# A change to a kernel

A Trainium2 kernel in Tile. Each change is traced through the code before it is run; then its result is given, and at the end why.

## The inputs

From the reference program:

~~~python
D_MODEL = 1024
BATCH = 1
SEQ = 512
DEPTH = 1
N_META = 16
BLOCK = 128
MLA_HEADS = 8
QK_NOPE = 64
QK_ROPE = 32
V_HEAD = 64
Q_LORA = 256
KV_LORA = 128
ROPE_THETA = 10000.0
MLA_WIDTH = MLA_HEADS * V_HEAD
CONV_CH = 512
CONV_K = 31
CONV_WIDTH = CONV_CH
MIX_WIDTH = MLA_WIDTH + CONV_WIDTH
IN_COLS = 2 * CONV_CH + Q_LORA + KV_LORA + QK_ROPE
N_KEYS = 128
N_EXPERTS = N_KEYS * N_KEYS
PEER_HEADS = 8
PEER_DK = 128
PEER_DK_HALF = PEER_DK // 2
PEER_TOPK = 16
PEER_CHUNK = 128
NORM_EPS = 1e-6
DEPTH_2 = 2
N_A_LAYERS = DEPTH_2 // 2
N_B_LAYERS = DEPTH_2 - N_A_LAYERS
CONV_WIDTH_2 = 3
FFN_HIDDEN = -(-8 * D_MODEL // (3 * 256)) * 256
N_HEADS = 16
N_KV_GROUPS = 4
HEADS_PER_GROUP = N_HEADS // N_KV_GROUPS
HEAD_DIM = 64
L_CMP = 32
D_CMP = 16
L_SLC = 64
N_SEL = 16
WINDOW = 512
CMP_HIDDEN = 256
Q_BLOCK = 64
N_KV_SETS = 6
RMS_EPS = 1e-5
NEG_INF = -1e30
FORCE_BONUS = 1e4
_drawn_inputs = setup_inputs
def setup_inputs(seed=0):
    out = dict(first_inputs(seed))
    for name, value in second_inputs(seed + 1).items():
        if name != "x":
            out[name + "_2"] = value
    return out
def setup_inputs(seed=0):
    import zlib
    import numpy as np
    out = dict(_drawn_inputs(seed))
    spreads = {}
    factors = {'g_q': 3.397,
     'b_conv_ln': 3.054,
     'g_out_attn': 3.25,
     'g_out_conv': 3.24,
     'g_ffn_norm': 7.147,
     'kv_norm_2': 8.0,
     'cmp_pe_k_2': 22.827,
     'cmp_pe_v_2': 60.604,
     'b_norm_2': 8.0,
     'f_norm_2': 3.506}
    for name, (base, spread) in spreads.items():
        noise = np.random.default_rng([zlib.crc32(name.encode()), seed]).standard_normal(out[name].shape)
        drawn = base * np.exp(spread * noise) if base else spread * noise
        out[name] = __import__('jax').numpy.asarray(drawn.astype(out[name].dtype))
    for name, factor in factors.items():
        out[name] = (out[name] * factor).astype(out[name].dtype)
    return out
~~~

## The kernel

This version passes the check below. Parts that the changes do not touch are left out, as marked.

~~~python
import math
from contextlib import ExitStack
import numpy as np
import concourse.bass as bass
import concourse.tile as tile
from concourse import mybir
F32 = mybir.dt.float32
F32R = mybir.dt.float32r
F16 = mybir.dt.float16
U32 = mybir.dt.uint32
AF = mybir.ActivationFunctionType
OP = mybir.AluOpType
AX = mybir.AxisListType
PSUM = bass.MemoryType.PSUM
D = 1024
T = 512
M0 = 16
TP = T + M0
# ... lines 19 to 23 left out
def _cols_layout():
    pos = 0
    for name, n in (("g_mix", 8), ("g_ffn", 8), ("g_final", 8), ("a_norm", 8), ("kv_norm", 8), ("b_norm", 8),
# ... lines 27 to 37 left out
NB = 1
ND = 1
CN = 1
N0 = 31
N1 = 24
# ... lines 43 to 49 stand in the diff
TD = T - sum(n for n, _ in GROUPS)
NSB = TD // SUB
# ... lines 52 to 57 stand in the diff
VP = 1
PF = 5
PA = (0, 1, 3, 4, 5)
GV = (1, 2, 4, 6)
class Stream:
    def __init__(self, nc, raw, rtag, split, htag, ltag, pieces, la_load, la_split, width=1024):
        self.nc, self.raw, self.rtag, self.sp, self.htag, self.ltag = nc, raw, rtag, split, htag, ltag
# ... lines 65 to 68 left out
    def pump(self, load_to, split_to):
        nc = self.nc
        while self.nload < min(load_to + 1, len(self.pieces)):
            src = self.pieces[self.nload]
            n = src.shape[-1]
            t = self.raw.tile([128, self.width], F32, name=self.rtag)
            nc.sync.dma_start(t[:, :n], src)
            self.r[self.nload] = (t, n)
            self.nload += 1
        while self.nsplit < min(split_to + 1, len(self.pieces)):
# ... lines 79 to 81 left out
            nc.scalar.copy(hi[:, :n], t[:, :n])
            eng = nc.gpsimd if self.nsplit in self.on_pool else nc.vector
            eng.tensor_tensor(lo[:, :n], t[:, :n], hi[:, :n].bitcast(F32), op=OP.subtract)
            self.hl[self.nsplit] = (hi, lo, t)
            self.nsplit += 1
    def get(self):
        p = self.pos
        self.pump(max(p, self.nload - 1), p)
        self.pos += 1
        self.pump(p + self.la_load, p + self.la_split)
        return self.hl.pop(p)
def build(tc, A, out, upto=99, tap=None):
    nc = tc.nc
    V, S, PE, GP = nc.vector, nc.scalar, nc.tensor, nc.gpsimd
    ctx = ExitStack()
    with ctx:
        ctx.enter_context(tc.manual_schedule())
        _body(tc, nc, V, S, PE, GP, A, out, upto, tap, ctx)
def _body(tc, nc, V, S, PE, GP, A, out, upto, tap, ctx):
    def pool(stack, name, bufs=1, **kw):
        if kw.get("space") != bass.MemoryType.DRAM:
            kw.setdefault("reuse_waits", "tile")
        return stack.enter_context(tc.tile_pool(name=name, bufs=bufs, **kw))
    cst = pool(ctx, "cst")
    wraw = pool(ctx, "wraw", 3)
    wsp = pool(ctx, "wsp", 2)
    xp = pool(ctx, "xp")
    sm = pool(ctx, "sm", 2)
# ... lines 110 to 116 stand in the diff
    def psum_set(kind):
        pstack[0].close()
        pstack[0] = ExitStack()
        psums.clear()
        for tag, banks, bufs in PSUM_SETS[kind]:
            psums[tag] = (pool(pstack[0], f"ps_{kind}_{tag}", bufs, space=PSUM), banks)
# ... lines 123 to 125 left out
    psum_set("gemm")
# ... lines 127 to 144 left out
    fresh = [c for f0, _, f1 in runs for c in f0 + f1]
    on_pool = set()
    for n, c in enumerate(ahead + fresh):
# ... lines 148 to 170 left out
    ws = Stream(nc, wraw, "wr", wsp, "wh", "wl", pieces, 2, 1)
    ws.on_pool = on_pool
# ... lines 173 to 175 left out
    ws.pump(0, -1)
    for k in range(8):
        nc.sync.dma_start(hT[:, k], A["hT"][:, k])
    ws.pump(1, -1)
# ... lines 180 to 186 left out
    def col(name, i=0):
        p, n = COLS[name]
        return cols[:, p + i:p + i + 1]
    def r32(ap):
        return ap.bitcast(F32)
    def split(hi, lo, src, g):
        if g is None:
            S.copy(hi, src)
            V.tensor_tensor(lo, src, r32(hi), op=OP.subtract)
        else:
            S.activation(hi, src, AF.Copy, scale=g)
            V.scalar_tensor_tensor(lo, src, g, r32(hi), op0=OP.mult, op1=OP.subtract)
    def mm3(ps, w, wc, xh, xl, first, last):
        wh, wl = w[0][:, wc:wc + 128], w[1][:, wc:wc + 128]
        PE.matmul(ps, lhsT=wh, rhs=xh, start=first, stop=False)
        PE.matmul(ps, lhsT=wh, rhs=xl, start=False, stop=False)
        PE.matmul(ps, lhsT=wl, rhs=xh, start=False, stop=last)
    def gemm(w, xh, xl, kc=8, c0=0):
        ps = bank()
        for k in range(kc):
            mm3(ps, w, c0 + k * 128, xh[:, k], xl[:, k], k == 0, k == kc - 1)
        return ps
# ... lines 209 to 212 left out
    class Norm:
# ... lines 214 to 216 left out
        def add(self, src, g=1.0):
            if self.first:
                S.activation(self.acc[:, :self.n], src, AF.Square, scale=g)
# ... lines 220 to 222 left out
            S.activation(sq[:, :self.n], src, AF.Square, scale=g)
# ... lines 224 to 227 left out
        def rows_mm(self, ps=None):
            self.ps = bank() if ps is None else ps
            for i, sl, m in self.blocks():
                PE.matmul(self.ps[:m, i:i + 1], lhsT=self.acc[:, sl], rhs=ones[:, 0:1], start=True, stop=True)
        def rows_fin(self, dim, e):
            sd = sm.tile([128, 5], F32, name="sd4")
            r = sm.tile([128, 5], F32, name="r4")
# ... lines 235 to 241 left out
        def spread(self, r, name="rq", ps=None, own=None):
            ps = bank() if ps is None else ps
            dg = sm.tile([128, TP], F32, name="sq")
            for i, sl, m in self.blocks():
                V.tensor_scalar(dg[:m, sl], ident[:m, :m], r[:m, i:i + 1], None, op0=OP.mult)
            rb = (own or sm).tile([128, TP], F32, name=name, bufs=1)
            PE.matmul(ps[:, :T], lhsT=ones, rhs=dg[:, :T], start=True, stop=True)
            S.copy(rb[:, :T], ps[:, :T])
            if self.n > T:
                m = self.n - T
                ps = bank()
                PE.matmul(ps[:, :m], lhsT=ones[:m], rhs=dg[:m, T:], start=True, stop=True)
                S.copy(rb[:, T:], ps[:, :m])
            return rb[:, :self.n]
        def rows(self, dim, e):
            self.rows_mm()
            return self.rows_fin(dim, e)
        def finish(self, dim, e, name="rB", own=None):
            return self.spread(self.rows(dim, e), name, own=own)
    def xtile(p, h="xh", l="xl", n=8, c=T, bufs=None):
# ... lines 262 to 273 left out
    with ExitStack() as st:
# ... lines 275 to 288 left out
        xh, xl = xtile(xp, c=TP)
        nrm = Norm(TP)
# ... lines 291 to 401 left out
        def get():
            w = ws.get()
            tick()
            return w
        pb = gemm_tp(ws.get(), 8, xh, xl)
        pa = gemm_tp(ws.get(), 8, xh, xl)
        rB = nrm.finish(D, 0)
# ... lines 409 to 421 left out
        ps = gemm_tp(get(), 8, xh, xl)
        nq.rows_mm()
        ckv = wka.tile([128, TP], F32, name="ckv")
        V.tensor_tensor(h2(ckv), halves(ps), h2(rB), op=OP.mult)
# ... lines 426 to 428 left out
        ps = gemm_tp(get(), 8, xh, xl)
# ... lines 430 to 437 left out
        pb = gemm_tp(get(), 8, xh, xl)
# ... lines 439 to 445 left out
        V.tensor_tensor(kr1, kr1, kr2, op=OP.add)
# ... lines 447 to 485 left out
        ps = bank()
# ... lines 487 to 492 left out
        NK = [min(128 * (i + 2), TP) for i in range(4)]
        PO = [sum(NK[:i]) for i in range(4)]
        QT = [512, 512, 384, 256, 128]
        TO = [sum(QT[:j]) for j in range(5)]
        Pb = [wkb.tile([128, sum(NK)], F32, name=f"P{z}") for z in range(3)]
# ... lines 498 to 501 left out
        ob = {}
        na = Norm(T)
        def rest():
            for j in (0,):
# ... lines 506 to 514 left out
                for k in range(0, 8, 2):
# ... lines 516 to 519 left out
                    yield
        def at_s(h):
            P = Pb[h % 3]
# ... lines 523 to 534 left out
            yield
            for i in range(4):
                L = M0 + 128 * (i + 1)
                x = P[:, PO[i]:PO[i] + L]
# ... lines 539 to 542 left out
                yield
            V.reciprocal(sm4[:, 2], sm4[:, 1])
            for i in range(4):
                x = P[:, PO[i]:PO[i] + M0 + 128 * (i + 1)]
                V.tensor_scalar(x, x, sm4[:, 2, i:i + 1], None, op0=OP.mult)
            yield
        def at_t(h, b):
            P, PT = Pb[h % 3], Tb[h % 2]
            pt = bank()
            blocks = ((0,), (1,), (2,), (3, 4))[b]
            c = 0
            for j in blocks:
                n = 128 if j < 4 else M0
                for i in range(max(j - 1, 0), 4):
                    PE.transpose(pt[:n, c:c + 128], P[:, PO[i] + 128 * j:PO[i] + 128 * j + n], ident)
                    c += 128
            n = QT[blocks[0]]
            (V.tensor_copy if b == 1 else S.copy)(PT[:, TO[b]:TO[b] + n], pt[:, :n])
            if b == 3:
                S.copy(PT[:M0, TO[4]:TO[4] + 128], pt[:M0, n:n + 128])
        def at_o(h, b):
            PT = Tb[h % 2]
            if h % 2 == 0 and b == 0:
                ob[h // 2] = bank("o")
            r = 64 * (h % 2)
            for j in ((0,), (1,), (2,), (3, 4))[b]:
                n = 128 if j < 4 else M0
                PE.matmul(ob[h // 2][r:r + 64, T - QT[j]:], lhsT=vt[j][:n, h * 64:(h + 1) * 64],
                          rhs=PT[:n, TO[j]:TO[j] + QT[j]], start=j == 0, stop=j == 4)
            if h % 2 and b == 3:
                c = h // 2
                na.add(ob[c])
                z = zt(c, F32R)
                XM.append((z[:, 0], z[:, 1]))
                split(*XM[c], ob[c], col("g_oa", c))
        more, done = rest(), None
        for k in range(11):
            if k == 2:
                done = next(more, 1)
                psum_set("mlb")
            soft = at_s(k) if k < 8 else iter(())
            next(soft, None)
            for b in range(4):
                if 2 <= k < 10:
                    at_t(k - 2, b)
                done = done or next(more, 1)
                if k >= 3:
                    at_o(k - 3, b)
                next(soft, None)
# ... lines 592 to 596 left out
            next(soft, None)
        if done == 1:
            tick(100, 100)
            cq_.append(conv_norm())
            next(cq_[0])
        while not cstep():
            pass
        psum_set("gemm")
# ... lines 605 to 607 left out
    if tap == "mixed":
        for k in range(8):
            x = (XM + XC)[k]
            V.tensor_tensor(hT[:, k, M0:], r32(x[0]), r32(x[1]), op=OP.add)
    H = [hT[:, k, M0:] for k in range(8)]
    def dump():
        for k in range(8):
            nc.sync.dma_start(out[k * 128:(k + 1) * 128, :], H[k])
    if upto <= 0:
        return dump()
    with ExitStack() as st:
        with st0 as st1:
            with ExitStack() as st2:
                xq = pool(st2, "xq")
                kbd = xq.tile([128, 8, 256], F32, name="kbd")
                nc.gpsimd.dma_start(kbd, A["keys"])
                xgh, xgl = xtile(xq, "xgh", "xgl")
                for d in range(8):
                    if d % 2 == 0:
                        w = ws.get()
# ... lines 628 to 630 left out
                    if d == 0:
                        ra = na.finish(512, 0, "rB")
                    cstep()
                    t = xq.tile([128, T], F32, name="tn", bufs=2)
                    V.tensor_tensor(t, pa, ra[:, :T], op=OP.mult)
                    V.tensor_tensor(H[d], t, H[d], op=OP.add)
# ... lines 637 to 639 left out
                nrm = Norm(T)
                for d in range(8):
                    if d % 2 == 0:
                        w = ws.get()
# ... lines 644 to 646 left out
                    V.tensor_tensor(H[d], pc, H[d], op=OP.add)
                    split(xgh[:, d], xgl[:, d], H[d], col("g_ffn", d))
                    nrm.add(H[d])
                if upto <= 1:
                    return dump()
                xnh, xnl = xtile(xp)
                gx = pool(st, "gx", side="right")
                xg = xq.tile([128, len(GROUPS), 8, 128], F32, name="xg")
                groups = []
                for n, P in GROUPS:
                    groups.append((T - n if not groups else groups[-1][0] - n, n, P))
                r4 = rB = None
                prev = None
                sS = []
                def scores(h, qT):
                    if h == 0:
                        sS.extend(zt(i).rearrange("p a (h n) -> p (a h n)", h=2)
                                  .rearrange("p (h a n) -> p h a n", h=4, a=2) for i in range(8))
                    ps = bank("d")
                    for i in range(4):
                        PE.matmul(ps[:, i * 256:(i + 1) * 256], lhsT=qT[:, i * 128:(i + 1) * 128],
                                  rhs=kbd[:, h], start=True, stop=True)
                    for i in range(4):
                        S.activation(sS[2 * i + h // 4][:, h % 4].rearrange("p a n -> p (a n)"), ps[:, i * 256:(i + 1) * 256],
                                     AF.Copy, scale=r4[:, i:i + 1])
                for h in range(8):
                    w = ws.get()
                    ps = gemm(w, xgh, xgl)
                    qT = xq.tile([128, T], F32, name="qT", bufs=2)
                    S.copy(qT, ps)
                    if h == 0:
                        r4 = nrm.rows(D, 0)
                        rB = nrm.finish(D, 0)
                    if prev is not None:
                        scores(*prev)
                    prev = (h, qT)
                    k = h
                    tn = xq.tile([128, T], F32, name="tn", bufs=2)
                    V.scalar_tensor_tensor(tn, H[k], col("g_ffn", k), rB[:, :T], op0=OP.mult, op1=OP.mult)
                    split(xnh[:, k], xnl[:, k], tn, None)
                    for a, (t0, n, P) in enumerate(groups):
                        V.tensor_copy(xg[:, a, k].rearrange("p (b t) -> p b t", b=P),
                                      tn[:, None, t0:t0 + n].to_broadcast([128, P, n]))
                scores(*prev)
                dup = gx.tile([128, len(GROUPS), 128], F32, name="dup")
                xt = []
                for a, (t0, n, P) in enumerate(groups):
                    V.tensor_copy(dup[:, a].rearrange("p (b t) -> p b t", b=P),
                                  ident[:, None, t0 - 384:t0 - 384 + n].to_broadcast([128, P, n]))
                    xt.append(gx.tile([128, 1024], F32, name="xt", bufs=len(GROUPS)))
                    ps = bank("d")
                    for k in range(8):
                        PE.transpose(ps[:, k * 128:(k + 1) * 128], xg[:, a, k], ident)
                    S.copy(xt[a], ps)
# ... lines 701 to 709 left out
            def u_chunk(c, p, bufs=3):
                w = ws.get()
                ps = bank()[:, :TD]
                for k in range(8):
                    mm3(ps, w, k * 128, xnh[:, k, :TD], xnl[:, k, :TD], k == 0, k == 7)
# ... lines 715 to 720 left out
            def pick(eg):
                for a, (t0, n, P) in enumerate(groups):
                    ps = bank()
                    PE.matmul(ps[:, :256], lhsT=dup[:, a], rhs=eg.rearrange("p a n -> p (a n)"), start=True, stop=True)
                    m = 128 // P
                    for b in range(P):
# ... lines 727 to 729 left out
            def gathered():
                todo = [(a, v, j) for a, (t0, m, P) in enumerate(groups) for v in (0, 1) for j in range(128 // P)]
                tiles = []
                def load(a, v, j):
                    g = gx.tile([128, 1024], F32, name="row", bufs=GB)
                    GP.indirect_dma_start(out=g, out_offset=None, in_=A["vr" if v else "ur"],
# ... lines 736 to 739 left out
                yield
                for n, (a, v, j) in enumerate(todo):
# ... lines 742 to 744 left out
                    t0, m, P = groups[a]
                    L = 128 // P
# ... lines 747 to 752 left out
                    elif j == 0:
# ... lines 754 to 757 left out
                    yield
                    if v and j == L - 1:
# ... lines 760 to 763 left out
                        h = hT[:, :, M0 + t0:M0 + t0 + m]
                        V.tensor_tensor(h, ps[:, :8 * m].rearrange("p (k t) -> p k t", k=8), h, op=OP.add)
            fold = gx.tile([128, len(GROUPS), 64], F32, name="fold")
            for a, (t0, n, P) in enumerate(groups):
                V.tensor_reduce(fold[:, a, :n], ident.rearrange("p (b t) -> p t b", b=P), op=OP.add, axis=AX.X)
            gat, gac = [], {}
            def gstep(n=1):
                for _ in range(n):
                    if gat and next(gat[0], 1):
                        gat.pop(0)
            def top16(chains):
                for dv, di, src, tmp in chains:
                    V.max(dv[:, 0:8], src)
                for dv, di, src, tmp in chains:
                    V.match_replace(tmp, in_to_replace=dv[:, 0:8], in_values=src, imm_value=-3.0e38)
                for dv, di, src, tmp in chains:
                    V.max_index(di[:, 0:8], dv[:, 0:8], src)
                for dv, di, src, tmp in chains:
                    V.max(dv[:, 8:16], tmp)
                for dv, di, src, tmp in chains:
                    V.max_index(di[:, 8:16], dv[:, 8:16], tmp)
            def route(i):
# ... lines 786 to 789 left out
                for h in range(0, 8, 2):
# ... lines 791 to 796 left out
                    yield 2.1
                    top16(ch[2:])
                    yield 2.1
                    ch = []
                    for u in range(2):
                        c = wk.tile([128, 112], F32, name="cand", bufs=2)
                        s0, s1 = sv[:, h + u, 0], sv[:, h + u, 1]
                        V.tensor_tensor(c[:, 0:64].rearrange("p (a b) -> p a b", a=4),
                                        s0[:, 0:4, None].to_broadcast([128, 4, 16]),
                                        s1[:, None, :].to_broadcast([128, 4, 16]), op=OP.add)
                        V.tensor_tensor(c[:, 64:112].rearrange("p (a b) -> p a b", a=12),
                                        s0[:, 4:16, None].to_broadcast([128, 12, 4]),
                                        s1[:, None, 0:4].to_broadcast([128, 12, 4]), op=OP.add)
# ... lines 810 to 812 left out
                    yield 2.4
# ... lines 814 to 819 left out
                yield 0.6
# ... lines 821 to 824 left out
                V.tensor_tensor(fl[:, 2:4], fl[:, 2:4], fl[:, 0:2], op=OP.subtract)
                V.tensor_tensor(fl[:, 2:4], fl[:, 2:4], fl[:, 4, None].to_broadcast([128, 2, 128]), op=OP.mult)
                V.tensor_tensor(fl[:, 0:2], fl[:, 0:2], fl[:, 2:4], op=OP.add)
                yield 2.0
                sif = wk.tile([128, 8, 2, 16], F16, name="sif", bufs=1)
                V.tensor_copy(sif, si)
                yield 0.3
                id01 = wk.tile([128, 3, 128], F32, name="id01", bufs=1)
                for p in range(2):
                    eq = wk.tile([128, SUB // 2, 128, 2], F16, name="o0", bufs=1).rearrange(
                        "p a (b c) t -> p (a b) (c t)", c=8)
                    V.tensor_tensor(eq, fl[:, p, :, None].to_broadcast([128, 128, 16]),
                                    io16[:, None, :].to_broadcast([128, 128, 16]), op=OP.is_equal)
                    yield 2.2
                    for h in range(8):
                        e = eq[:, h * 16:(h + 1) * 16]
                        V.tensor_tensor(e, e, sif[:, h, p, None, :].to_broadcast([128, 16, 16]), op=OP.mult)
# ... lines 842 to 862 left out
                pt = bank()
# ... lines 864 to 963 left out
        def v_pass(r, h, steps, after=None):
            acc = [bank("d") for _ in range(2)]
            for j, c in enumerate(order[r]):
                w = vst.get()
# ... lines 968 to 970 left out
                for fn, arg in steps.get(j, ()):
# ... lines 972 to 976 left out
            for fn, arg in steps.get(RUN, ()):
# ... lines 978 to 982 left out
            if after is not None:
                after(range(4 * h, 4 * h + 4))
        st9 = {}
        def enter(ks):
# ... lines 987 to 993 left out
            for k in ks:
                split(st9["x"][0][:, k], st9["x"][1][:, k], H[k], st9["g"][:, k:k + 1])
            for k in ks:
                st9["n"][0].add(H[k])
                st9["n"][1].add(H[k], col("g_final", k))
        def skew(seq, ahead_):
            st_ = {}
            for j, c in enumerate(seq):
                if c is not None:
# ... lines 1003 to 1009 left out
        for i, c in enumerate(early):
# ... lines 1011 to 1024 left out
        for j, c in enumerate(sp_[6 - nf:]):
            steps0.setdefault(j, []).append((load_a, c))
        for r in range(len(runs)):
# ... lines 1028 to 1038 left out
            for j, c in enumerate(sp_):
                steps.setdefault(max(0, len(f0) + j - 2), []).append((load_a, c))
            if last:
                while gat:
                    gstep()
                st9["w"] = ws.get()
# ... lines 1045 to 1052 left out
    with ExitStack() as st:
        la = pool(st, "la")
        wk = pool(st, "wk3", 2)
        xh, xl = st9["x"]
        n1, n2 = st9["n"]
        first = [(st9["w"], bank()), (ws.get(), bank())]
        for ks in (range(4), range(4, 8)):
            for w, ps in first:
                for k in ks:
                    mm3(ps, w, k * 128, xh[:, k], xl[:, k], k == 0, k == 7)
        first = [ps for w, ps in first]
        def prod():
            return first.pop(0) if first else gemm(ws.get(), xh, xl)
        yh, yl = xtile(la, "yh", "yl")
        R = None
        for j in range(8):
            ps = prod()
            if R is None:
                n1.rows_mm(bank("d"))
                n2.rows_mm(bank("d"))
                r1 = n1.rows_fin(D, 0)
# ... lines 1074 to 1076 left out
                S.activation(t[:, 1], t[:, 0], AF.Sqrt, bias=eps[:, 1:2], scale=1.0 / D)
                V.reciprocal(t[:, 2], t[:, 1])
                V.tensor_tensor(t[:, 3], t[:, 2], r1[:, :4], op=OP.mult)
                ps3 = gemm(ws.get(), xh, xl)
                R = n2.spread(t[:, 3], "rB", bank("d"))
                r1 = n1.spread(r1, "rq", bank("d"))
                R2 = la.tile([128, T], F32, name="R2")
                V.tensor_tensor(R2, R, R, op=OP.mult)
                first.append(gemm(ws.get(), xh, xl))
# ... lines 1086 to 1092 left out
            V.tensor_scalar(u, cv[:, 0:T], col("a_conv", 3 * j), None, op0=OP.mult)
            for i in (1, 2):
                V.scalar_tensor_tensor(u, cv[:, i:i + T], col("a_conv", 3 * j + i), u, op0=OP.mult, op1=OP.add)
            V.tensor_tensor(u, u, R, op=OP.mult)
            ps = gemm(ws.get(), xh, xl) if j else ps3
            y = wk.tile([128, T], F32, name="cc")
            V.tensor_tensor(y, ps, u, op=OP.mult)
            split(yh[:, j], yl[:, j], y, None)
            V.scalar_tensor_tensor(H[j], H[j], col("g_final", j), r1, op0=OP.mult, op1=OP.mult)
        nrm = Norm(T)
        for d in range(8):
            ps = gemm(ws.get(), yh, yl)
            V.tensor_tensor(H[d], ps, H[d], op=OP.add)
            if d == 0:
                xh, xl = xtile(xp)
            split(xh[:, d], xl[:, d], H[d], col("f_norm0", d))
            nrm.add(H[d])
    if upto <= 3:
        return dump()
    def ffn(xh, xl, nrm, after):
        with ExitStack() as st:
            fp = pool(st, "fp")
            wk = pool(st, "wkf", 2)
            ah, al = xtile(fp, "ah", "al", NF)
            rB = None
            for f in range(NF):
                ps = gemm(ws.get(), xh, xl)
                if rB is None:
                    rB = nrm.finish(D, 1)
                t = wk.tile([128, T], F32, name="ft")
                V.tensor_tensor(t, ps, rB[:, :T], op=OP.mult)
                S.activation(t, t, AF.Silu)
                V.tensor_tensor(t, t, rB[:, :T], op=OP.mult)
                ps = gemm(ws.get(), xh, xl)
                a = wk.tile([128, T], F32, name="fa")
                V.tensor_tensor(a, ps, t, op=OP.mult)
                split(ah[:, f], al[:, f], a, None)
            for d in range(8):
                ps = bank()
                for q, (a, b) in enumerate(((0, 8), (8, 16), (16, 22))):
                    w = ws.get()
                    for f in range(a, b):
                        mm3(ps, w, (f - a) * 128, ah[:, f], al[:, f], f == 0, f == NF - 1)
                V.tensor_tensor(H[d], ps, H[d], op=OP.add)
                after(d)
    st8 = {}
    def after0(d):
# ... lines 1140 to 1142 left out
        split(st8["x"][0][:, d], st8["x"][1][:, d], H[d], col("kv_norm", d))
        st8["n"].add(H[d])
    ffn(xh, xl, nrm, after0)
    if upto <= 4:
        return dump()
    with ExitStack() as stB:
        kp = pool(stB, "kp")
# ... lines 1150 to 1155 left out
        GP.memset(vbd, 0.0)
        qf = kp.tile([128, 8, T], F32, name="qf")
        PTc = kp.tile([128, 4, T], F32, name="PTc")
        nc.gpsimd.dma_start(PTc, A["cmpb"])
        dist = kp.tile([128, 512], F32, name="dist")
        nc.gpsimd.dma_start(dist, A["dist"])
# ... lines 1162 to 1167 stand in the diff
                    PE.matmul(ps[:, i * 128 + c * 64:i * 128 + c * 64 + 64],
                              lhsT=qf[:, 2 * g + c, i * 128:(i + 1) * 128], rhs=kbc[:, g],
# ... lines 1170 to 1192 stand in the diff
                dp = pool(stD, "dp")
                Xc = [dp.tile([128, 16, 4, 31], F32, name=f"Xc{i}") for i in range(2)]
                pe = dp.tile([128, 2, 2, 16], F32, name="pe")
                nc.gpsimd.dma_start(pe, A["pe"])
                w2 = dp.tile([128, 2, 2, 64], F32, name="w2")
                nc.gpsimd.dma_start(w2, A["w2"])
                w1t, w1s = [], [(s, q) for s in range(2) for q in range(4)]
                def w1_load():
                    if w1s:
                        w1t.append(dp.tile([128, 1024], F32, name="w1t", bufs=5))
                        nc.gpsimd.dma_start(w1t[-1], A["w1"][w1s.pop(0)])
                for _ in range(5):
                    w1_load()
                rB = None
                for f in range(8):
                    ps = gemm(ws.get(), xh, xl)
                    if rB is None:
                        r4 = nrm.rows(D, 1)
                        rB = nrm.finish(D, 1)
                    kf = dp.tile([128, T], F32, name="kf", bufs=2)
                    V.tensor_tensor(kf, ps, rB[:, :T], op=OP.mult)
                    for a in range(2):
                        gs = slice(64 * a, 64 * a + 64)
                        if f < 4:
                            s, g = f // 2, 2 * (f % 2) + a
                            for u in range(2):
                                (GP if u else V).tensor_tensor(
                                    Xc[s][64 * u:64 * u + 64, :, g, :].rearrange("p l n -> p n l"),
                                    kf[gs, 16 * u:16 * u + 496].rearrange("p (n l) -> p n l", l=16),
                                    pe[gs, s, u, None, :].to_broadcast([64, 31, 16]), op=OP.add)
                        else:
                            sg = 4 * ((f - 4) // 2) + 2 * (f % 2) + a
                            for u in range(2):
                                S.copy(kst[0][64 * u:64 * u + 64, sg], kf[gs])
                            for u in range(2):
                                V.tensor_tensor(kst[1][64 * u:64 * u + 64, sg], kf[gs], r32(kst[0][gs, sg]),
                                                op=OP.subtract)
                pv = [bank("d") for _ in range(2)]
                for q in range(4):
                    w = ws.get()
                    for i in range(4):
                        o = pv[i // 2][:, (i % 2) * 512:(i % 2) * 512 + 512]
                        for kk in range(2):
# ... lines 1236 to 1238 left out
                            PE.matmul(o, lhsT=xh[:, k, sl], rhs=w0, start=k == 0, stop=False)
                            PE.matmul(o, lhsT=xh[:, k, sl], rhs=w1, start=False, stop=False)
                            PE.matmul(o, lhsT=xl[:, k, sl], rhs=w0, start=False, stop=k == 7)
                for i in range(4):
                    S.activation(vt[:, i], pv[i // 2][:, (i % 2) * 512:(i % 2) * 512 + 512], AF.Copy,
                                 scale=r4[:, i:i + 1])
                bh, bl = xtile(xp)
                for k in range(8):
                    split(bh[:, k], bl[:, k], H[k], col("b_norm", k))
# ... lines 1248 to 1266 left out
                                  rhs=w2[:, 1, c], start=c == 0, stop=c == 1)
                for u in range(2):
                    S.copy(kbc[64 * u:64 * u + 64, :, 32 * u:32 * u + 31],
                           ps[:64, :124].rearrange("p (g n) -> p g n", g=4))
# ... lines 1271 to 1276 stand in the diff
                gT = dp.tile([48, T], F32, name="gT")
                V.tensor_tensor(gT, ps[:48], rB[:48, :T], op=OP.mult)
                S.activation(gT, gT, AF.Sigmoid)
                for f in range(8):
                    ps = gemm(ws.get(), bh, bl)
                    V.scalar_tensor_tensor(qf[:, f], ps, -0.125, rB[:, :T], op0=OP.mult, op1=OP.mult)
                    if f == 0:
                        ps = bank()
# ... lines 1285 to 1290 stand in the diff
                        cmp_b(f // 2 - 1, xf)
        psum_set("nsa")
        yp = pool(stB, "yp")
        yh, yl = xtile(yp, "yh", "yl")
        with ExitStack() as stC:
            ap = pool(stC, "ap")
            pa = xp.tile([128, 3 * 1280], F32, name="xh")
            pb = xp.tile([128, 4096], F32, name="xl")
            Pb = [pa[:, z * 1280:(z + 1) * 1280] for z in range(3)]
# ... lines 1300 to 1315 stand in the diff
                P = Pb[u % 3]
                sm4 = ap.tile([128, 3, 4], F32, name="sm4", bufs=4)
                sms[u] = sm4
                ps = {}
                for i in range(4):
# ... lines 1321 to 1325 left out
                        o = ps[0][:, 256:512]
                        ps[1] = o
                    for z in range(2):
                        PE.matmul(o, lhsT=qs[h][:, i * 128:(i + 1) * 128], rhs=kst[z][:, sg, :N],
# ... lines 1330 to 1335 stand in the diff
                        V.tensor_tensor_reduce(x, in0=ps[e][:, :L], in1=bt[h][:, 512 - L:], scale=1.0, scalar=3.0e38,
                                               op0=OP.add, op1=OP.min, accum_out=sm4[:, 0, e:e + 1])
# ... lines 1338 to 1345 stand in the diff
                V.reciprocal(sm4[:, 2], sm4[:, 1])
                V.tensor_tensor(sm4[:, 2], sm4[:, 2], gt[:, :, 3 * h + 1 + s], op=OP.mult)
                for i in range(4):
                    x = P[:, PO[i]:PO[i] + 128 * (i + 1)]
                    V.tensor_scalar(x, x, sm4[:, 2, i:i + 1], None, op0=OP.mult)
            def at_t(u, b):
                P, PT = Pb[u % 3], Tb[u % 2]
                pt = bank()
                c = 0
                for j in ((0,), (1,), (2, 3))[b]:
# ... lines 1356 to 1362 stand in the diff
                c = h // 2
                if b == 0 and h % 2 == 0 and s == 0:
                    ob[c] = bank("o")
                    PE.matmul(ob[c], lhsT=vbd[:, c // 2, 128 * (c % 2):128 * (c % 2) + 128], rhs=PTc[:, c // 2],
                              start=True, stop=False)
                r = 64 * (h % 2)
                for j in ((0,), (1,), (2, 3))[b]:
                    v0 = s * 256 + 64 * (h // 4)
                    PE.matmul(ob[c][r:r + 64, 128 * j:], lhsT=vt[:, j, v0:v0 + 64],
                              rhs=PT[:, TO[j]:TO[j] + 512 - 128 * j], start=False, stop=s == 1 and j == 3)
                if b == 2 and h % 2 and s:
# ... lines 1374 to 1384 stand in the diff
                    if 2 <= k < n + 2:
                        at_t(k - 2, b)
                    if b == NB_ and 1 <= k < n + 1:
                        at_n(k - 1)
                    if k >= 3:
                        at_o(k - 3, b)
                    if b == 1 and late:
                        c = late.pop()
                        V.tensor_tensor(yl[:, c], ob.pop(c), r32(yh[:, c]), op=OP.subtract)
                next(soft, None)
            V.tensor_tensor(yl[:, 7], ob.pop(7), r32(yh[:, 7]), op=OP.subtract)
        psum_set("gemm")
        nrm = Norm(T)
        for d in range(8):
            ps = gemm(ws.get(), yh, yl)
            V.tensor_tensor(H[d], ps, H[d], op=OP.add)
            if d == 0:
                xh, xl = xtile(xp)
            split(xh[:, d], xl[:, d], H[d], col("f_norm1", d))
            nrm.add(H[d])
    if upto <= 5:
        return dump()
    def after1(d):
# ... lines 1408 to 1410 left out
        if d < 7:
            st8["n"].add(H[d])
        else:
            sq = sm.tile([128, TP], F32, name="sq")
            S.activation(sq[:, :T], H[d], AF.Square)
            n = st8["n"]
            n.ps = bank()
            for z in (n.acc, sq):
                for i in range(4):
                    PE.matmul(n.ps[:, 4 * (z is sq) + i:4 * (z is sq) + i + 1], lhsT=z[:, i * 128:(i + 1) * 128],
                              rhs=ones[:, 0:1], start=True, stop=True)
        S.activation(H[d], H[d], AF.Copy, scale=col("final_norm", d))
    ffn(xh, xl, nrm, after1)
# ... lines 1424 to 1427 left out
    n.ps = m2[:, 0]
    ps = bank()
    rB = n.spread(n.rows_fin(D, 1), ps=ps)
    for i, d in enumerate((7, 0, 1, 2, 3, 4, 5, 6)):
        if i in (2, 5):
            GP.tensor_tensor(H[d], H[d], rB, op=OP.mult)
        else:
            V.tensor_tensor(H[d], H[d], ps, op=OP.mult)
        (nc.sync, nc.scalar)[i % 2].dma_start(out[d * 128:(d + 1) * 128, :], H[d])
_INS = []
def prep(I):
    f = np.float32
    I = {k: np.asarray(v) for k, v in I.items()}
# ... lines 1441 to 1454 left out
    put("g_ffn", colT(I["g_ffn_norm"][0]))
# ... lines 1456 to 1555 left out
~~~

## The check

Each version is built for the chip and then run in the instruction-level simulator with its race detector on. The run must end, and the outputs must be finite and agree with the reference within bounds. A version can fail by a data race, a semaphore race, a deadlock, NaN or inf, wrong values, a read of memory that it has not written, or a refusal by the build. The simulator fills memory that was never written with NaN and refuses most reads of bytes that still belong to an earlier tile. Tile gives a tile its slot at its first write; tiles of one tag take their slots in the order in which the code first writes them, while other ready work may be reordered; a deadlock over slots is found when the kernel is built.

## Change 1, to the kernel above

~~~diff
--- before.py
+++ after.py
@@ -43,7 +43,7 @@
 N2 = 24
 N3 = 0
 NDB = 1
-NB_ = 1
+NB_ = 0
 RUN = 8
 SUB = 16
 GROUPS = ((64, 2), (32, 4))
@@ -52,6 +52,10 @@
 GR = (0, 3)
 GB = 3
 GU = 1
+QG = 1
+DC = ()
+CK = 2
+HD = 2
 LG = 6
 GP_ = 2
 EL = 1
@@ -110,7 +114,7 @@
     PSUM_SETS = {"gemm": (("m", 1, 4), ("d", 2, 2)),
                  "mla": (("sA", 1, 1), ("sB", 1, 1), ("d", 2, 1), ("m", 1, 1), ("o", 1, 1), ("g", 2, 1)),
                  "mlb": (("sA", 1, 1), ("sB", 1, 1), ("d", 2, 1), ("m", 1, 3), ("o", 1, 1)),
-                 "nsa": (("s", 1, 3), ("m", 1, 3), ("o", 1, 2))}
+                 "nsa": (("s", 1, 3), ("m", 1, 4), ("o", 1, 1))}
     psums = {}
     pstack = [ExitStack()]
     ctx.callback(lambda: pstack[0].close())
@@ -1162,6 +1166,10 @@
         va = kp.tile([128, 1], F32, name="va")
         nc.gpsimd.dma_start(va, A["va"])
         def cmp_a(g, x):
+            for _ in cmp_s(g, x):
+                pass
+            return x.rearrange("p h n -> p (h n)")
+        def cmp_s(g, x):
             ps = bank()
             for i in range(4):
                 for c in range(2):
@@ -1170,23 +1178,37 @@
                               start=True, stop=True)
             xf = x.rearrange("p h n -> p (h n)")
             V.tensor_tensor(xf, ps, PTc[:, g], op=OP.add)
+            yield
             mn = kp.tile([128, 3, 16], F32, name="cmn", bufs=2)
             V.tensor_reduce(mn[:, 0], x, op=OP.min, axis=AX.X)
+            yield
             V.tensor_tensor(x, x, mn[:, 0, :, None].to_broadcast([128, 16, 32]), op=OP.subtract)
+            yield
             S.activation(xf, xf, AF.Exp, scale=-1.0)
+            yield
             V.tensor_reduce(mn[:, 1], x, op=OP.add, axis=AX.X)
             V.reciprocal(mn[:, 2], mn[:, 1])
             gg = gt.rearrange("p i (h c) -> p i h c", c=3)[:, :, 4 * g:4 * g + 4, 0]
             m4 = mn[:, 2].rearrange("p (i h) -> p i h", i=4)
             V.tensor_tensor(m4, m4, gg, op=OP.mult)
             V.tensor_scalar(mn[:, 2, 0:4], mn[:, 2, 0:4], va, None, op0=OP.mult)
+            yield
             V.tensor_tensor(x, x, mn[:, 2, :, None].to_broadcast([128, 16, 32]), op=OP.mult)
-            return xf
         def cmp_b(g, xf):
             pt = bank()
             for i in range(4):
                 PE.transpose(pt[:, i * 128:(i + 1) * 128], xf[:, i * 128:(i + 1) * 128], ident)
             S.copy(PTc[:, g], pt)
+        qs, bt = {}, {}
+        def head(h):
+            hi0, lo0 = (0, 64) if h % 2 == 0 else (64, 0)
+            q = hp.tile([128, T], F32R, name="qst", bufs=2)
+            src = qf[hi0:hi0 + 64, h // 2]
+            (GP.tensor_copy if QG else S.copy)(q[hi0:hi0 + 64], src)
+            GP.tensor_tensor(q[lo0:lo0 + 64], src, r32(q[hi0:hi0 + 64]), op=OP.subtract)
+            b = hp.tile([128, 512], F32, name="bt", bufs=2)
+            GP.tensor_scalar(b, dist, float(2.0 ** (-8.0 * (h + 1) / 16)), None, op0=OP.mult)
+            qs[h], bt[h] = q, b
         nrm, (xh, xl) = st8["n"], st8["x"]
         with ExitStack() as stC:
             with ExitStack() as stD:
@@ -1271,6 +1293,7 @@
                 for h in range(4):
                     S.copy(vbd[32 * h:32 * h + 31, :, 64 * h:64 * h + 64],
                            ps[:31, 512:768].rearrange("p (g n) -> p g n", g=4))
+            hp = pool(stB, "hp")
             with ExitStack() as stD:
                 dp = pool(stD, "dq")
                 ps = gemm(ws.get(), bh, bl)
@@ -1285,6 +1308,8 @@
                         for i in range(4):
                             PE.transpose(ps[:, i * 48:i * 48 + 48], gT[:, i * 128:(i + 1) * 128], ident[:48, :48])
                         S.copy(gt.rearrange("p i c -> p (i c)"), ps[:, :192])
+                    if f == 5:
+                        head(0)
                     if f in (2, 4, 6):
                         xf = cmp_a(f // 2 - 1, dp.tile([128, 16, 32], F32, name="xc", bufs=2))
                     elif f in (3, 5, 7):
@@ -1300,16 +1325,7 @@
             Tb = [pb[:, z * 1280:(z + 1) * 1280] for z in range(2)]
             PO = [0, 128, 384, 768]
             TO = [0, 512, 896, 1152]
-            qs, bt, ob, sms = {}, {}, {}, {}
-            def head(h):
-                hi0, lo0 = (0, 64) if h % 2 == 0 else (64, 0)
-                q = ap.tile([128, T], F32R, name="qst", bufs=2)
-                src = qf[hi0:hi0 + 64, h // 2]
-                S.copy(q[hi0:hi0 + 64], src)
-                GP.tensor_tensor(q[lo0:lo0 + 64], src, r32(q[hi0:hi0 + 64]), op=OP.subtract)
-                b = pb[:, 3072 + 512 * (h % 2):3584 + 512 * (h % 2)]
-                GP.tensor_scalar(b, dist, float(2.0 ** (-8.0 * (h + 1) / 16)), None, op0=OP.mult)
-                qs[h], bt[h] = q, b
+            ob, sms = {}, {}
             def at_s(u):
                 h, s = u // 2, u % 2
                 sg = 4 * s + h // 4
@@ -1330,6 +1346,8 @@
                                   start=z == 0, stop=z == 1)
                     if i == 0:
                         continue
+                    if i == HD and s == 0 and h + 1 < 16:
+                        head(h + 1)
                     for e in ((0, 1) if i == 1 else (i,)):
                         L = 128 * (e + 1)
                         x = P[:, PO[e]:PO[e] + L]
@@ -1338,8 +1356,6 @@
                         S.activation(x, x, AF.Exp, bias=sm4[:, 0, e:e + 1], scale=-1.0,
                                      accum_out=sm4[:, 1, e:e + 1])
                     yield
-                if s == 0 and h + 1 < 16:
-                    head(h + 1)
                 yield
             def at_n(u):
                 h, s, P, sm4 = u // 2, u % 2, Pb[u % 3], sms.pop(u)
@@ -1356,7 +1372,7 @@
                     for i in range(j, 4):
                         PE.transpose(pt[:, c:c + 128], P[:, PO[i] + 128 * j:PO[i] + 128 * j + 128], ident)
                         c += 128
-                (V.tensor_copy if b == 1 and u % 2 else S.copy)(PT[:, TO[b]:TO[b] + c], pt[:, :c])
+                (V.tensor_copy if (b, u % 4) in DC else S.copy)(PT[:, TO[b]:TO[b] + c], pt[:, :c])
             def at_o(u, b):
                 h, s = u // 2, u % 2
                 PT = Tb[u % 2]
@@ -1374,11 +1390,13 @@
                     S.copy(yh[:, c], ob[c])
                     late.append(c)
             n, late = 32, []
-            head(0)
-            xf = cmp_a(3, Pb[2][:, :512].rearrange("p (h n) -> p h n", n=32))
+            xc = ap.tile([128, 16, 32], F32, name="xc")
+            c3 = cmp_s(3, xc)
             for k in range(n + 3):
-                if k == 2:
-                    cmp_b(3, xf)
+                if CK <= k < CK + 6:
+                    next(c3, None)
+                if k == CK + 8:
+                    cmp_b(3, xc.rearrange("p h n -> p (h n)"))
                 soft = at_s(k) if k < n else iter(())
                 for b in range(3):
                     next(soft, None)
~~~

### Trace

1. Diff in order.
 - `NB_` 1 to 0: `at_n(k-1)` runs in trip b=0.
 - New constants `QG=1`, `DC=()`, `CK=2`, `HD=2`.
 - PSUM "nsa": "m" goes from 3 to 4 slots, "o" from 2 to 1, "s" stays at 3.
 - `cmp_a` becomes a wrapper over the generator `cmp_s`, with five yields.
 - `head` moves out. `qst` and `bt` live in a new pool `hp` (2 slots each), and the hi copy is on GpSimd.
 - `hp` opens on `stB`. `head(0)` runs at f==5.
 - `head(h+1)` is called inside `at_s` at i==2.
 - `at_t` copies are all on ScalarE.
 - Group 3 of the compressed branch uses a tile `xc`, spread over k=2..7, with `cmp_b` at k=10.

2. `NB_=0`. At k, b=0 the order is `next(soft)`, `at_t(k-2,0)`, `at_n(k-1)`. `at_n(k-1)` needs the exps and `accum_out` of `at_s(k-1)`. Four `next` calls per k (three in the b loop, one after) cover yields at i=1,2,3, so those are written in trip k-1. `at_t(k-2)` reads probabilities normalised in trip k-1. For k=5, `at_s` writes `Pb[2]`, whose former user u=2 was transposed in k=4. The rotation of three holds.

3. PSUM total: 3+4+1 = 8 banks, the same as 3+3+2. It fits the eight 2 KiB banks.

4. `cmp_s` for group 3. `next(c3)` runs for k=2,3,4,5,6,7, which is six calls against five yields. The sixth call runs the last multiply by `mn[:, 2]`. `cmp_b(3, ...)` at k=10 then reads a finished `xc`. First reader of `PTc[:, 3]` as probabilities: c//2 == 3, so c=6, h=12, u=24, `at_o(24,0)` at k=27. That is well after k=10. The bias content of `PTc[:, 3]` is read at k=2, before the overwrite. For groups 0..2 the wrapper drains the generator and returns the same view. `cmn` has 2 slots and only one live user. This part closes.

5. `head`. `head(0)` at f=5 reads `qf[0:64, 0]`, written at f=0, and `dist`, loaded earlier. `head(1)` is called at k=0, i=2, and is first used at k=2. `head(2)` at k=2 takes the slots of head 0, whose last readers are in `at_s(1)` at k=1. Inside trip k=2 the reduction reads `bt[1]`, the other slot. The last call is h=14 making `head(15)`. The slots hold.

6. `GP.tensor_copy(q[hi0:hi0+64], src)` touches SBUF only, with the same partitions in and out, so it is legal. The next GpSimd instruction reads those partitions and writes the other half. The Trainium skill's GPSIMD page says consecutive Pool instructions are no barrier between cores, and a semaphore wait is needed. Both accesses are on a pool tile, so the dependency tracker sees the read after write and supplies the wait. No hand-written semaphore is involved.

7. Space. `hp` adds 2·2048 + 2·2048 = 8 KiB per partition. `ap` loses 4 KiB of `qst` and gains 2 KiB of `xc`. The total cannot be formed from the printed lines. `hp` is pushed on `stB` while `stC` is open, but no printed line puts a pool on that `stC`, so its close frees nothing beneath `hp`. `yp` and `ap` open later.

8. "o" with one slot. Allocation is `ob[c] = bank("o")` at b==0, h even, s==0. Last readers: `S.copy(yh[:, c], ob[c])` at b==2 of u=4c+3, and the deferred `V.tensor_tensor(yl[:, c], ob.pop(c), ...)` under `if b == 1 and late`. Run by hand:
 - k=3, b=0: u=0, `ob[0]` takes the only slot.
 - k=6, b=2: u=3, last matmul, `S.copy`, `late=[0]`.
 - k=7, b=0: u=4, h=2, s=0, `ob[1]=bank("o")` and its matmul with `vbd`, `start=True`.
 - k=7, b=1: only here does VectorE read `ob[0]`.
 The new tile's first write stands in the code ahead of the old tile's last read. With two slots that was harmless. With one, the matmul must wait for the VectorE subtraction.

9. Does another engine's order close that into a cycle? After the blocked matmul, PE still has to issue, in trip b=1, the scores of i=2 for u=7 (`PE.matmul(o, lhsT=qs[h]...)`). On VectorE at b=1, `next(soft)` comes first and emits `V.tensor_tensor_reduce(x, in0=ps[e]...)` for e=2, which needs those scores. The `yl` subtraction follows it. So:
 - PE's `ob[1]` matmul waits for V's `yl[:, 0]` subtraction.
 - That subtraction stands behind V's reduction of i=2.
 - The reduction waits for PE scores that stand behind the `ob[1]` matmul.
 MATMULs start and complete in program order and VectorE is strict FIFO by the Trainium skill's TensorE page, so the hardware queues do not break it.

10. Could the scheduler hoist the subtraction? It depends only on `ob[0]` and `yh[:, 0]`, both ready after k=6, so a free reordering could place it ahead. Yet the body runs under `tc.manual_schedule()`, and the kernel interleaves its work by hand with generators, which points to code order per engine. What that mode does exactly is not printed, so this remains the uncertainty.

11. Does the passing code show late readers under full slots? `first = [(st9["w"], bank()), (ws.get(), bank())]` appears to split a third piece while two are held, with `wsp` at 2. There ScalarE waits for matmuls that need nothing later from ScalarE, so no cycle forms. It says nothing in favour of the "o" case. In the "mla" and "mlb" sets, "o" also has one slot, but `na.add(ob[c])` and `split(*XM[c], ob[c], ...)` stand before the next allocation.

12. Remaining places. `at_t` copies on ScalarE are legal PSUM reads. The fourth "m" slot only loosens waits. Ends of the loop: k=31 allocates `ob[7]` while c=6 is pending in `late`, the same pattern as k=7. The final subtraction of `ob.pop(7)` is after the loop and has no successor.

13. Weighing. Values, rotations and the generator count hold. The one fault is the single "o" slot against the deferred read, met first at k=7 and repeated every four trips. Under code order it is certain, and it would be found as a slot deadlock at build. A scheduler that moves the subtraction forward would save it. The forecast is a deadlock.

Verdict before the run: it deadlocks (chance of passing: 36 in 100).

### Result

The version deadlocked.

~~~text
DeadlockException: Deadlock detected!
Tile wr_22247 (needed by I-22248, InstDMACopy from kernel.py::79) is waiting for a slot of tag 'wr' (without tag= or offset=, a tile's tag is its name) of pool 'wraw' (bufs=3); all of that tag's slots are held by wr_20497, wr_22173, wr_22210.
Tile qst_20947 (needed by I-20948, InstTensorCopy from kernel.py::1207) is waiting for a slot of tag 'qst' (without tag= or offset=, a tile's tag is its name) of pool 'hp' (bufs=2); all of that tag's slots are held by qst_20743, qst_20845.
Tile o_20894 (needed by I-20895, InstMatmult from kernel.py::1382) is waiting for a slot of tag 'o' (without tag= or offset=, a tile's tag is its name) of pool 'ps_nsa_o' (bufs=1); all of that tag's slots are held by o_20690.
If the tiles on a line above must be live at the same time, raise bufs= for their tag or give some of them another tag.
  line 1570, in kernel: with tile.TileContext(nc) as tc:
~~~

## Trying a fix

Steps 8 and 9 found it. o_20894 is `ob[1]` and o_20690 is `ob[0]`, under `bufs=1` set by the change. qst_20947, blocked by qst_20743 and qst_20845, is the knock-on in `head`. The repair emits the deferred subtraction before `at_o` takes the slot.

~~~diff
--- before.py
+++ after.py
@@ -1405,9 +1405,9 @@
                     if b == NB_ and 1 <= k < n + 1:
                         at_n(k - 1)
+                    if b == 0 and late:
+                        c = late.pop()
+                        V.tensor_tensor(yl[:, c], ob.pop(c), r32(yh[:, c]), op=OP.subtract)
                     if k >= 3:
                         at_o(k - 3, b)
-                    if b == 1 and late:
-                        c = late.pop()
-                        V.tensor_tensor(yl[:, c], ob.pop(c), r32(yh[:, c]), op=OP.subtract)
                 next(soft, None)
             V.tensor_tensor(yl[:, 7], ob.pop(7), r32(yh[:, 7]), op=OP.subtract)
~~~

At k=7, b=0 the subtraction now follows only the i=1 reductions and `at_n(6)`, whose scores and exps precede the `ob[1]` matmul in code. Hence no cycle remains, and `late` is filled at b=2 and emptied one trip later for every c up to 6. The remaining risk is a hidden fault: the unprinted space total with `hp`, or a race from `head` on GpSimd. Both look less likely than a pass. Chance of passing: 84 in 100.

The patched version passed the check.

The pass confirms that moving the subtraction to b=0, before `at_o`, cures the fault; the patched version was not run on a chip. The rest of the change, the single "o" slot included, is kept. With that single slot, `ob[c+1]` cannot start until `ob[c]` is read. No other place needs mending. The forecast's "follows only" is false: at k=7 the sixth `next(c3, None)` puts its multiply ahead too.

## Why change 1 failed

The deciding rule comes from the message and the code: a tag with one slot admits its next tile only after the last reader of the old one. Where each engine keeps the order of the code, as under `tc.manual_schedule()`, that reader must not wait, directly or through the work ahead of it on its own engine, for work queued behind the new tile's first write. Before the change, `("o", 1, 2)` gave the next pair's tile a second slot, so the subtraction at b=1 could stay behind its first matmul.

On a chip. The build stops while the instructions are being ordered, so no program exists and nothing reaches a chip.

The trace in hindsight. The forecast was right, by the real cause. Steps 8 and 9 decided it, and both hold. The recounts hold: 3+4+1 = 8 banks, six `next(c3)` calls for k=2 to 7, u=3 finishing at k=6, u=28 allocating `ob[7]` at k=31. Step 10 left open whether the scheduler could hoist the subtraction; the deadlock settles that it did not, and the patched version passes once the code itself places it earlier. Step 10 rested on the unprinted behaviour of `tc.manual_schedule()`, step 11 on a partly left-out `Stream`. The message adds the qst and wr waits, which the trace did not name. The space total that step 7 could not form did not stop the patched version.

To carry over. When a change cuts the slots of a tag, find the last reader of each tile, deferred reads such as `late` included. Check that it stands before the first write of the tile that takes its slot, or that neither it nor anything ahead of it on its engine needs work queued behind that write.
